# A change to a kernel

A Trainium2 kernel in Tile. Each change is traced through the code before it is run; then its result is given, and at the end why.

## The inputs

From the reference program:

~~~python
D_MODEL = 1024
BATCH = 1
SEQ = 2048
DEPTH = 1
D_INNER = D_MODEL
HEAD_DIM = 64
N_HEADS = D_INNER // HEAD_DIM
N_MIXERS = 2
GRID_W = 64
NA_ROWS = 8
NA_COLS = 16
NA_QBLOCK = 16
NA_KBLOCK = NA_QBLOCK + NA_COLS
DIL_PAIRS = ((128, 1), (512, 4), (2048, 16))
N_DIL_GROUPS = len(DIL_PAIRS)
RMS_EPS = 1e-6
NEG_INF = -1e30
kernel_name = "hybrid_natten_dilated_encoder"
_drawn_inputs = setup_inputs
def setup_inputs(seed: int = 0) -> dict:
    key = jax.random.key(seed)
    ks = jax.random.split(key, 10)
    f32 = jnp.float32
    n_in_a = 4 * D_INNER
    n_in_b = (3 * N_DIL_GROUPS + 1) * D_INNER
    return {
        "x": jax.random.normal(ks[0], (BATCH, SEQ, D_MODEL), f32),
        "norm_0": 1.0 + 0.02 * jax.random.normal(ks[1], (D_MODEL,), f32),
        "w_in_0": jax.random.normal(ks[2], (D_MODEL, n_in_a), f32) * D_MODEL ** -0.5,
        "rpb_0": 0.02 * jax.random.normal(ks[3], (N_HEADS, 2 * NA_ROWS - 1, 2 * NA_COLS - 1), f32),
        "w_out_0": jax.random.normal(ks[4], (D_INNER, D_MODEL), f32) * D_INNER ** -0.5,
        "norm_1": 1.0 + 0.02 * jax.random.normal(ks[5], (D_MODEL,), f32),
        "w_in_1": jax.random.normal(ks[6], (D_MODEL, n_in_b), f32) * D_MODEL ** -0.5,
        "w_out_1": jax.random.normal(ks[7], (D_INNER, D_MODEL), f32) * D_INNER ** -0.5,
        "norm_f": 1.0 + 0.02 * jax.random.normal(ks[8], (D_MODEL,), f32),
    }
def setup_inputs(seed=0):
    import zlib
    import numpy as np
    out = dict(_drawn_inputs(seed))
    spreads = {}
    factors = {'norm_0': 8.0, 'rpb_0': 24.106, 'norm_f': 8.985}
    for name, (base, spread) in spreads.items():
        noise = np.random.default_rng([zlib.crc32(name.encode()), seed]).standard_normal(out[name].shape)
        drawn = base * np.exp(spread * noise) if base else spread * noise
        out[name] = __import__('jax').numpy.asarray(drawn.astype(out[name].dtype))
    for name, factor in factors.items():
        out[name] = (out[name] * factor).astype(out[name].dtype)
    return out
~~~

## The kernel

This version passes the check below. Parts that the changes do not touch are left out, as marked.

~~~python
from contextlib import ExitStack
import numpy as np
import concourse.bass as bass
import concourse.tile as tile
from concourse import mybir
from concourse._compat import with_exitstack
from concourse.masks import make_identity
F32 = mybir.dt.float32
F32R = mybir.dt.float32r
BF16 = mybir.dt.bfloat16
I32 = mybir.dt.int32
AF = mybir.ActivationFunctionType
OP = mybir.AluOpType
PSUM = bass.MemoryType.PSUM
DRAM = bass.MemoryType.DRAM
S, D, H, HD = 2048, 1024, 16, 64
# ... lines 17 to 22 left out
RES_BUFS, RES_EARLY = 3, 1
# ... lines 24 to 27 left out
TAB_N = [(k1 - k0) * 24 for _, k0, k1 in TABLES]
# ... lines 29 to 48 left out
def build(ctx, tc, x, xr, xt, wg, tab, w_out, n0, nf, out):
# ... lines 50 to 57 left out
    wod = {f: dram.tile([128, 4, 2, 512], F32, name=f"wod{f}") for f in ("T1", "T2", "T3", "T4")}
# ... lines 59 to 61 left out
    one = ctx.enter_context(tc.tile_pool(name="one", bufs=1))
    xs = pool("xs", 32)
    wp = pool("wp", 8)
    raw = pool("raw", 6)
# ... lines 66 to 69 left out
    def vh(shape, dt, nm):
        if not vhalf:
            t = vp([128, 1024], dt, nm)
            vhalf.extend((t[:, :512], t[:, 512:]))
        return vhalf.pop(0)
# ... lines 75 to 79 left out
    ep = pool("ep", 2)
# ... lines 81 to 84 left out
    more = pool("more", 2)
    ev = pool("ev", 8)
    rbp = pool("rbp", 3)
# ... lines 88 to 91 left out
    z = ev([128, 512], BF16, "z")
    nc.vector.memset(z, 0.0)
    zp = bank(512, "zp")
    for _ in range(8):
        nc.tensor.matmul(zp, z[:, :128], z, start=True, stop=True)
    ident = one.tile([128, 128], F32, name="ident")
    make_identity(nc, ident)
# ... lines 99 to 101 left out
    rt = one.tile([128, 16], F32, name="rt")
    rth = one.tile([128, 8], F32, name="rth")
    g0 = one.tile([128, NK], F32, name="g0")
    accs = [one.tile([128, 512], F32, name=f"acc{i}") for i in range(2)]
    nc.scalar.dma_start(g0, n0)
    def rsqrt(y, m, n):
# ... lines 108 to 110 left out
        nc.vector.tensor_scalar(y.bitcast(I32), h, -1, 0x5F3759DF, op0=OP.mult, op1=OP.add)
        for _ in range(3):
            nc.gpsimd.tensor_tensor(a, y, y, OP.mult)
            nc.gpsimd.tensor_tensor(a, a, m, OP.mult)
            nc.gpsimd.tensor_scalar(a, a, -0.5, 1.5, op0=OP.mult, op1=OP.add)
            nc.gpsimd.tensor_tensor(y, y, a, OP.mult)
# ... lines 117 to 120 left out
    def load_item(it):
        kind, a, b = it
        t = raws[it] = raw([128, 512], F32, "raw")
# ... lines 124 to 128 left out
    def use_item(it):
        kind, a, b = it
        state["event"] = clock[0]
        t = raws.pop(it)
        if kind == "w":
# ... lines 134 to 137 left out
            split_to(wh[b][:, :, o:o + 256], wl[b][:, :, o:o + 256], t, None)
        else:
# ... lines 140 to 142 left out
            nc.vector.tensor_tensor(l, t, h.bitcast(F32), OP.subtract)
# ... lines 144 to 150 left out
    def stats(*cs):
        n = 4 * len(cs)
        m = tiny.tile([128, 8], F32, name="m")[:, :n]
        for i, c in enumerate(cs):
            ss = rows.pop(c)
            nc.vector.tensor_tensor(m[:, 4 * i:4 * i + 4], ss[:, 0:8:2], ss[:, 1:8:2], OP.add)
        nc.vector.tensor_scalar(m, m, 1.0 / D, EPS, op0=OP.mult, op1=OP.add)
        y = rt[:, 4 * cs[0]:4 * cs[0] + n]
        rsqrt(y, m, n)
        if cs[0] < 2:
            nc.gpsimd.tensor_scalar(rth[:, 4 * cs[0]:4 * cs[0] + n], y, 0.5, 1.0, op0=OP.mult, op1=OP.mult)
    dgs = {}
# ... lines 163 to 170 stand in the diff
    def spread_rstd(c):
        p = bank(512, "prb")
        h, l = dgs.pop(c)
        nc.tensor.matmul(p, onesr, h, start=True, stop=False)
        nc.tensor.matmul(p, onesr, l, start=False, stop=True)
        rb[c] = rbp([128, 512], F32, "rb")
        if c < 2:
            nc.scalar.activation(lay("k", rb[c]), of("k", p), AF.Copy)
        else:
            nc.scalar.activation(rb[c], p, AF.Copy)
    def reorder_rstd(c):
        t = rbp([128, 512], F32, "rb")
# ... lines 183 to 198 left out
    def load_ahead():
        while state["loaded"] < min(len(items), state["used"] + AHEAD):
            load_item(items[state["loaded"]])
            state["loaded"] += 1
    def consume(n, asked=False, turn=False):
        for _ in range(n):
# ... lines 205 to 214 left out
    def need(it):
        while it in items[state["used"]:]:
# ... lines 217 to 224 left out
    def store(key, lag, f):
        n = len(later)
        while n and later[n - 1][0] > clock[0] + lag:
            n -= 1
        later.insert(n, (clock[0] + lag, key, f))
    def due(n):
        clock[0] += n
        while later and later[0][0] <= clock[0]:
            later.pop(0)[2]()
    written = set()
    def must(*keys):
        assert all(k in written for k in keys), keys
        for n in range(len(later) - 1, -1, -1):
            if later[n][1] in keys:
                for _ in range(n + 1):
                    later.pop(0)[2]()
                break
    def evac(kind, hp, c, p, then):
        tmp = ev([128, 512], F32, "tmp")
        nc.vector.tensor_tensor(lay(kind, tmp), of(kind, p), lay(kind, rb[c]), OP.mult)
        then.append(lambda: give(kind, hp, c, tmp))
    def give(kind, hp, c, t, bank_=False):
        while sum(e[1][0] in "kqg" for e in later) > 1:
            later.pop(0)[2]()
        s = slice(c * 512, c * 512 + 512)
        written.add((kind, hp, c))
        to, at = (lambda o: lay(kind, o), of(kind, t)) if bank_ else (lambda o: o, t)
        if kind == "g":
            sg = ev([128, 512], F32, "sg")
            nc.scalar.activation(to(sg), at, AF.Tanh, scale=0.5)
            nc.vector.scalar_tensor_tensor(to(sg), to(sg), 1.0, at, op0=OP.add, op1=OP.mult)
            store(("g", hp, c), 12, lambda: nc.sync.dma_start(sgd[hp][:, s], sg))
            return
        if bank_:
            t = ev([128, 512], F32, kind)
            nc.scalar.activation(to(t), at, AF.Copy)
        store((kind, hp, c), 12, lambda: nc.sync.dma_start((qd if kind == "q" else kd)[hp][:, s], t))
    def evac_v(u, t, p):
        v = ev([128, 512], F32, "v")
        nc.scalar.activation(v, p, AF.Copy, scale=rth[:, t:t + 1] if t < 8 else 0.5)
        dst = vd[u].rearrange("h n d -> n h d")[t * 128:t * 128 + 128]
        written.add(("v", u, t))
        store(("v", u, t), 8, lambda: nc.sync.dma_start(dst, v.rearrange("p (h d) -> p h d", h=4)))
    order7 = (1, 6, 2, 7, 5, 4, 3)
# ... lines 269 to 281 stand in the diff
        def form(n, P):
            src = A[n, uses[P][0]]
            F[n, P] = t = wp([128, 2, 512], F32R, "f")
            split_to(t[:, 0], t[:, 1], src, HD ** -0.5 if us[n][0] == "q" else None)
        def sum_(n, f):
            a, b, o = {"S1": ("A21", "A22", OP.add), "S2": ("S1", "A11", OP.subtract),
                       "S3": ("A11", "A21", OP.subtract), "S4": ("A12", "S2", OP.subtract)}[f]
            A[n, f] = xp([128, 512], F32, "s") if f in ("S1", "S2") else A[n, {"S3": "A21", "S4": "A12"}[f]]
            nc.vector.tensor_tensor(A[n, f], A[n, a], A[n, b], o)
        def product(n, P):
# ... lines 292 to 295 left out
            x, t = X1[uses[P][1]], F.pop((n, P))
# ... lines 297 to 303 left out
        def keep(n):
            kind = us[n][0]
            U[n, 1] = ep([128, 512], F32, "p1")
            nc.scalar.activation(lay(kind, U[n, 1]), of(kind, B[n, 1]), AF.Copy)
        def add(n, i, P):
            kind = us[n][0]
            U[n, i] = xp([128, 512], F32, "u")
            nc.vector.tensor_tensor(lay(kind, U[n, i]), of(kind, B[n, P]), lay(kind, U[n, 1]), OP.add)
        def out_(n, a, c, P, u, then):
            kind, j = us[n]
            tmp = ev([128, 512], F32, "tmp")
            nc.vector.tensor_tensor(lay(kind, tmp), of(kind, B[n, P]), lay(kind, u), OP.add)
# ... lines 316 to 329 stand in the diff
            if f and n + 1 <= last:
                sum_(n + 1, f)
        def run():
            then = []
            for i, (n, P) in enumerate(seq):
                product(n, P)
                kind, j = us[n]
                now, then = then, []
                if P == 1:
                    keep(n)
                elif P == 6:
                    add(n, "2", 6)
                elif P == 2:
                    if c0 == 0:
                        evac(kind, 2 * j, c0, B[n, 2], then)
                    else:
                        then.append(lambda kind=kind, j=j, p=B[n, 2]: give(kind, 2 * j, c0, p, True))
                elif P == 7:
                    add(n, "3", 7)
                elif P == 5:
                    out_(n, 1, c0 + 1, 5, U[n, "3"], then)
                elif P == 4:
                    out_(n, 1, c0, 4, U[n, 1], then)
                elif P == 3:
                    out_(n, 0, c0 + 1, 3, U[n, "2"], then)
                for f in now:
                    f()
                ahead(i)
                also(n - last, i - 7 * n)
            for f in then:
                f()
        return ahead, run
# ... lines 362 to 364 left out
    def load_x(c0, f, k, to, cols=slice(0, 512)):
        r, c = int(f[1]) - 1, int(f[2]) - 1 + c0
        nc.sync.dma_start(to[:, cols], xt[(4 * r + k) * 128:(4 * r + k + 1) * 128, c * 512 + cols.start:c * 512 + cols.stop])
    def normed(f, c, k, t):
        nc.vector.scalar_tensor_tensor(t, t, gain(f, k), rb[c], op0=OP.mult, op1=OP.mult)
    def split_to(h, l, t, scale):
        if scale is None:
            nc.scalar.activation(h, t, AF.Copy)
            nc.vector.tensor_tensor(l, t, h.bitcast(F32), OP.subtract)
        else:
            nc.scalar.activation(h, t, AF.Copy, scale=scale)
            nc.vector.scalar_tensor_tensor(l, t, scale, h.bitcast(F32), op0=OP.mult, op1=OP.subtract)
    VR, W = {}, {}
    def load_v0(u, a, b, t=None, cols=slice(0, 512), by=nc.sync):
        key = u, a, b
        if key not in VR:
            VR[key] = t or raw([128, 512], F32, "raw")
        o = 512 * b
        by.dma_start(VR[key][:, cols], wg[KINDS["v"] + 2 * u + a, :, o + cols.start:o + cols.stop])
    def split_v(u, a, b, ks=(0, 1), by=None, fresh=True):
        t = VR[u, a, b].rearrange("p (k c) -> p k c", c=256)
        if ks[0] == 0 and (a == 0 if by is None else a == 1) and fresh:
# ... lines 387 to 389 left out
        if by is None:
            nc.scalar.activation(h, t[:, k], AF.Copy)
        else:
            by.tensor_copy(h, t[:, k])
        nc.vector.tensor_tensor(l, t[:, k], h.bitcast(F32), OP.subtract)
# ... lines 395 to 398 left out
    def values_of(X1, u, ts, ks):
        for t in ts:
            if ks[0] == 0:
                ps[t] = bank(512, "pv")
        for k in ks:
            x = X1["B%d%d" % (k // 4 + 1, ts[0] // 4 % 2 + 1)][k % 4]
            h, l = W[u, k // 2][0][:, k % 2], W[u, k // 2][1][:, k % 2]
            for m, (a, b) in enumerate(((x[0], h), (x[0], l), (x[1], h))):
                for t in ts:
# ... lines 408 to 417 left out
    def weights_ahead(k, i):
        b = RW.setdefault(k, {})
        if i == 0:
            t = mkp([128, 3, 512], F32, "raww")
            b.update(zip(("B11", "B12", "B21", "B22"), [t[:, j] for j in range(3)] + [lp([128, 512], F32, "raww")]))
# ... lines 423 to 425 left out
        if 3 <= i <= 6:
            to, x_, y_, o = (("B22", "B22", "B12", OP.subtract), ("B12", "B12", "B11", OP.subtract),
                             ("B11", "B11", "B22", OP.add), ("B21", "B21", "B11", OP.subtract))[i - 3]
            nc.vector.tensor_tensor(b[to], b[x_], b[y_], o)
        if 7 <= i <= 10:
            f, t = (("T2", b["B11"]), ("T3", b["B22"]), ("T1", b["B12"]), ("T4", b["B21"]))[i - 7]
            h, l = ev([128, 512], F32R, "wh"), t.bitcast(F32R)
            split_to(h, l, t, None)
            for m, v in enumerate((h, l)):
                written.add(("wo", k, f, m))
                store(("wo", k, f, m), 6, lambda m=m, v=v: nc.sync.dma_start(wod[f][:, k, m], v.bitcast(F32)))
    X2 = {}
    L2 = {}
    more_rows = {}
    def stage_one():
# ... lines 441 to 447 stand in the diff
              for f in ("B11", "B21", "B22")}
        spot = mkp([128, 3, 512], F32, "spot")
        land = {f: [p([128, 512], F32, "land") for _ in range(4)] for f, p in (("x22", xp), ("x11", vh))}
        land["x12"] = fours(kp, 2, F32)
        land["x12"] += fours(kp, 2, F32)
        sixth = sixths()
        land["x21"] = [spot[:, k] for k in range(3)] + [lp([128, 512], F32, "land")]
        row_at = [rbp([128, 512], F32, "row") for _ in range(3)]
        slots = places_of([(sp, 1)] * 2 + sixth + [(emp, 4)] * 2 + [(kp, 2)] * 2 + [(vh, 1)] * 2 + [(qp, 1)] * 2)
        def load(f, k):
            load_x(0, f, k, land[f][k])
        def split(f, t, k, scale=None):
            if f == "T4":
                X1.setdefault(f, []).append((xs([128, 512], F32R, "h"), xs([128, 512], F32R, "l")))
            elif f[0] == "T":
                X1.setdefault(f, []).append((next(slots), next(slots)))
            split_to(*X1[f][k], t, -1.0 if f == "T3" else scale and gain(scale, k))
        rows_in = {}
        def load_rows(*hs):
            for t, j in hs:
                rows_in[t, j] = row_at.pop(0)
                nc.sync.dma_start(rows_in[t, j], xr[t * 128:t * 128 + 128, 512 * j:512 * j + 512])
        def square_rows(*hs):
# ... lines 471 to 478 stand in the diff
            if m < 8 and i == 2:
                more_rows[m] = xp([128, 512], F32, "row"), xp([128, 512], F32, "row")
                for j in range(2):
                    nc.sync.dma_start(more_rows[m][j], xr[(8 + m) * 128:(9 + m) * 128, 512 * j:512 * j + 512])
            if m < 8 and i == 6:
                for j, t in enumerate(more_rows.pop(m)):
                    square(8 + m, j, t)
                if m in (3, 7):
                    stats(2 + m // 4)
            if (n, i) == (-3, 1):
                diagonal(2)
            if (n, i) == (-3, 3):
                spread_rstd(2)
            if (n, i) == (-3, 5):
                spot2 = mkp([128, 3, 512], F32, "spot")
                L2["x11"] = [spot2[:, k] for k in range(3)] + [lp([128, 512], F32, "land")]
                for k in range(4):
                    load_x(2, "x11", k, L2["x11"][k])
            if (n, i) == (-2, 2):
                L2["x21"] = [xp([128, 512], F32, "land") for _ in range(4)]
                for k in range(4):
                    load_x(2, "x21", k, L2["x21"][k])
# ... lines 501 to 503 left out
            if (n, i) == (-3, 4):
                diagonal(3)
            if n == 0:
                if i == 0:
                    for a, b in ((0, 0), (1, 0), (0, 1)):
                        load_v0(0, a, b)
                    X2["B11"] = [(xs([128, 512], F32R, "h"), xs([128, 512], F32R, "l")) for _ in range(4)]
                    for k in (0, 1):
                        split_to(*X2["B11"][k], L2["x11"][k], None)
                elif i == 1:
                    for a, b in ((1, 1), (0, 2), (1, 2)):
                        load_v0(0, a, b)
                    for k in (2, 3):
                        split_to(*X2["B11"][k], L2["x11"][k], None)
                    split_v(0, 0, 0)
                    split_v(0, 1, 0)
                elif i == 2:
                    X2["B21"] = [(xs([128, 512], F32R, "h"), xs([128, 512], F32R, "l")) for _ in range(4)]
                    split_v(0, 0, 1)
                elif i == 3:
                    split_v(0, 1, 1)
                    L2["x12"] = [vh([128, 512], F32, "land") for _ in range(4)]
                    for k in range(4):
                        load_x(2, "x12", k, L2["x12"][k])
                    for a in range(2):
                        load_v0(0, a, 3)
                elif i in (4, 5):
                    for k in (0, 1) if i == 4 else (2, 3):
                        split_to(*X2["B21"][k], L2["x21"][k], None)
                    if i == 5:
                        split_v(0, 0, 2)
# ... lines 535 to 541 stand in the diff
        nc.scalar.activation(onesr, ones, AF.Copy)
        load_v0(0, 1, 0, cols=parts_[0])
        load_x(0, "x11", 0, land["x11"][0], parts_[1])
        load_v0(0, 0, 0, cols=parts_[1])
        load_v0(0, 1, 0, cols=parts_[1])
        load("x11", 1)
        for b in (1, 2, 3):
# ... lines 549 to 555 left out
        for b in range(2):
            for a in range(2):
                load_v0(1, a, b)
                load_v0(1, a, b + 2)
                load("x12", 2 * b + a)
        for k in range(4):
            load("x22", k)
        halves_of = lambda c: [(4 * c + t, j) for t in range(4) for j in range(2)]
        U = {}
        blocks = {"A11": (0, 0), "A12": (0, 2), "A21": (1, 0), "A22": (1, 2)}
        places_v = {"S1": "A21", "S2": "A11", "S3": "A21", "S4": "A21"}
        WV_ = {}
# ... lines 568 to 570 left out
        def sum_v(f, *qs):
            x, y, o = {"S1": ("A21", "A22", OP.add), "S2": ("A21", "A11", OP.subtract),
                       "S3": ("A22", "A11", OP.subtract), "S4": ("A12", "A11", OP.subtract)}[f]
            for a, b in qs:
                nc.vector.tensor_tensor(raw_v(places_v[f], a, b), raw_v(x, a, b), raw_v(y, a, b), o)
        def form_v(f, b, as_=(0, 1)):
            if as_[0] == 0:
                WV_[f, b] = wp([128, 2, 512], F32R, "wh"), wp([128, 2, 512], F32R, "wl")
            for a in as_:
                t = raw_v(places_v.get(f, f), a, b).rearrange("p (k c) -> p k c", c=256)
                s = slice(a * 256, a * 256 + 256)
                split_to(WV_[f, b][0][:, :, s], WV_[f, b][1][:, :, s], t, None)
        bank_of = {1: 1, 2: 1, 3: 5, 6: 6, 7: 6, 4: 6, 5: 5}
        B = {}
        plan = []
        step = [0]
        def products_v(P, ts, ks):
            f = uses[P][0]
            for t in ts:
                if P == bank_of[P] and ks[0] == 0:
                    B[P, t] = bank(512, "pv")
                for k in ks:
                    x = X1[uses[P][1]][k]
                    h, l = (w[:, k % 2] for w in WV_[f, k // 2])
                    for m, (a, b) in enumerate(((x[0], h), (x[0], l), (x[1], h))):
                        while plan and plan[0][0] <= step[0]:
                            plan.pop(0)[1]()
                        nc.tensor.matmul(B[bank_of[P], t], a[:, t * 128:t * 128 + 128], b,
                                         start=P == bank_of[P] and k == 0 and m == 0, stop=k == 3 and m == 2,
                                         skip_group_check=True)
                        due(1)
                        step[0] += 1
        def send_v(u, t, v):
# ... lines 604 to 610 stand in the diff
            U[1, t] = xp([128, 512], F32, "u")
            nc.scalar.activation(U[1, t], B[1, t], AF.Copy)
        def add_v(to, P, t, x, made=None):
            U[to, t] = made or U[x, t]
            nc.vector.tensor_tensor(U[to, t], B[bank_of[P], t], U[x, t], OP.add)
        def t1(*ks):
            for k in ks:
                nc.vector.tensor_tensor(land["x12"][k], land["x12"][k], land["x11"][k], OP.subtract)
        def y1(*ks):
            for k in ks:
                T2[k] = ev([128, 512], F32, "y")
                nc.scalar.activation(T2[k], land["x12"][k], AF.Copy, scale=gain("x11", k))
        def less(to, x, *ks):
            for k in ks:
                t = land[x][k]
                nc.vector.scalar_tensor_tensor(T2[k] if to == "T2" else t, t, gain(x, k), T2[k], op0=OP.mult, op1=OP.subtract)
        T2 = {}
        spare = [ep([128, 512], F32, "u") for _ in range(2)] + [more([128, 512], F32, "u") for _ in range(2)]
        C11 = {}
        def cut(f, x, *ks):
            for k in ks:
                split(f, T2[k] if f == "T2" else land[x[:3]][k], k, x if f[0] == "B" else "x11" if f == "T1" else None)
        qs = [(a, b) for b in range(2) for a in range(2)]
        def at(n, f, *a):
            plan.append((n, lambda: f(*a)))
            plan.sort(key=lambda e: e[0])
        def copy_v(t):
            C11[t] = ev([128, 512], F32, "v")
# ... lines 639 to 702 stand in the diff
                for h in range(2):
                    for a in ((1, 0) if h == 0 else ()):
                        t = raw_v("A11", a, 0).rearrange("p (k c) -> p k c", c=256)
                        s = slice(a * 256, a * 256 + 256)
                        hi, lo = (w[:, :1, s] for w in WV_["A11", 0])
                        if a:
                            nc.vector.tensor_copy(hi, t[:, :1])
                        else:
                            split_to(*(t_[:, parts_[h]] for t_ in X1["B11"][0]), land["x11"][0][:, parts_[h]], gain("x11", 0))
                            nc.scalar.activation(hi, t[:, :1], AF.Copy)
                        nc.vector.tensor_tensor(lo, t[:, :1], hi.bitcast(F32), OP.subtract)
                    if h:
                        split_to(*(t_[:, parts_[h]] for t_ in X1["B11"][0]), land["x11"][0][:, parts_[h]], gain("x11", 0))
                    products_v(1, (2 * h, 2 * h + 1), (0,))
                continue
            for a in range(2):
                t = raw_v("A11", a, 0).rearrange("p (k c) -> p k c", c=256)
                s = slice(a * 256, a * 256 + 256)
                split_to(*(w[:, 1:, s] for w in WV_["A11", 0]), t[:, 1:], None)
            cut("B11", "x11", 1)
            products_v(1, range(4), (1,))
        products_v(1, range(4), (2, 3))
        products_v(2, range(4), (0, 1))
        products_v(2, range(4), (2, 3))
        for P in (5, 6, 7, 4, 3):
            products_v(P, range(4), (0,))
            products_v(P, range(4), (1,))
            products_v(P, range(4), (2, 3))
# ... lines 731 to 736 stand in the diff
        x22 = [xp([128, 512], F32, "land") for _ in range(4)]
        sixth = sixths()
        for k in range(4):
            load_x(2, "x22", k, x22[k])
        slots = {"T2": places_of([(emp, 4)] + [(kp, 2)] * 2),
                 "T3": places_of([(sp, 1)] * 2 + sixth),
                 "T4": places_of([(vh, 1)] * 4 + [(emp, 4)])}
        def also(n, i):
            if then:
                then.pop(0)()
            if -10 <= n < -2:
                weights_ahead(*divmod(7 * (n + 10) + i, 14))
            if (n, i) == (-1, 5):
                again = mkp([128, 3, 512], F32, "again")
                L2["x12"] = [again[:, k] for k in range(3)] + [lp([128, 512], F32, "again")]
                for k in range(4):
                    load_x(2, "x12", k, L2["x12"][k])
            if n == 0:
                if i == 0:
# ... lines 756 to 758 left out
                    for k in range(4):
                        normed("x12", 3, k, L2["x12"][k])
                if i in (1, 2, 3):
                    consume(1)
                if i == 4:
                    consume(1)
                    X2["B12"] = [(xs([128, 512], F32R, "h"), xs([128, 512], F32R, "l")) for _ in range(4)]
                if i in (4, 5):
                    for k in (0, 1) if i == 4 else (2, 3):
                        split_to(*X2["B12"][k], L2["x12"][k], None)
                if i in (5, 6):
                    consume(2)
        ahead, run = seven_products(units_two, 2, X2, also)
        def pair(u, ts, *do):
            for b in range(4):
                values_of(X2, u, ts, (2 * b, 2 * b + 1))
                if b < len(do):
                    do[b]()
        def both(*fs):
            return lambda: [f() for f in fs]
        def block(f, x, *ks):
            def g():
                if f not in X2:
                    X2[f] = [(xs([128, 512], F32R, "h"), xs([128, 512], F32R, "l")) for _ in range(4)]
                for k in ks:
                    normed(f, 3, k, x[k])
                    split_to(*X2[f][k], x[k], None)
# ... lines 786 to 790 left out
        def v(u, *ts):
            return lambda: [evac_v(u, t, ps[t]) for t in ts]
        def t123(*ks):
            def g():
                for k in ks:
                    a, b, c = x11[k], x12[k], x22[k]
                    e = nc.gpsimd if k == 3 else nc.vector
                    e.tensor_tensor(c, c, b, OP.subtract)
                    e.tensor_tensor(b, b, a, OP.subtract)
                    e.tensor_tensor(a, a, c, OP.add)
            return g
        def t4(*ks):
            def g():
                for k in ks:
                    nc.gpsimd.tensor_tensor(x21[k], x21[k], x11[k], OP.subtract)
            return g
        def form(f, x, *ks):
            def g():
                for k in ks:
                    h, l = next(slots[f]), next(slots[f])
                    X2.setdefault(f, []).append((h, l))
                    split_to(h, l, x[k], None)
            return g
        def t1(*ks):
            def g():
                for k in ks:
                    split_to(*X2["B12"][k], x12[k], None)
                X2["T1"] = X2["B12"]
            return g
# ... lines 820 to 829 stand in the diff
        for k in range(NK):
            for c in (2, 3):
                hh[k, c], hl[k, c] = X2["B%d%d" % (k // 4 + 1, c - 1)][k % 4]
    def values_left():
        for t in range(8, 16):
            c, o = t // 4, slice(t % 4 * 128, t % 4 * 128 + 128)
            p = bank(512, "pv")
# ... lines 837 to 840 left out
            for k in range(NK):
                if t >= 13 and ready["loaded"] < 2 and og_ready(ready["loaded"]):
# ... lines 843 to 848 left out
                for m, (x_, w_) in enumerate(((hh[k, c], h), (hh[k, c], l), (hl[k, c], h))):
# ... lines 850 to 920 left out
    def scores(i, between=None):
# ... lines 922 to 924 left out
        for C in cs:
# ... lines 926 to 929 left out
            for h, b in enumerate(FOURS[C % 2]):
# ... lines 931 to 937 left out
            got.append((C, pst))
        ST[i] = st = tiny.tile([128, 12], F32, name="st")
        for j, (C, pst) in enumerate(got):
# ... lines 941 to 951 left out
    def normalise(i):
        st = ST.pop(i)
        nc.vector.reciprocal(st[:, 8:12], st[:, 4:8])
        for j, C in enumerate(pairs[i][2]):
            for s in range(2):
# ... lines 957 to 959 left out
                else:
                    nc.gpsimd.tensor_scalar(X[i, C][s], X[i, C][s], st[:, o:o + 1], 1.0, op0=OP.mult, op1=OP.mult)
    def turns(m):
# ... lines 963 to 966 left out
        for j in range(3):
# ... lines 968 to 970 left out
            for s in range(2):
                for C in range(4):
                    for h in range(2):
# ... lines 974 to 976 left out
                        nc.tensor.transpose(to_, XF[2 * m + C // 2, C][s][q, j * k:j * k + k], ident[q, q])
# ... lines 978 to 981 left out
    def values(m):
# ... lines 983 to 985 left out
        vt = VT.pop((p, T))
        t = PT.pop(m).rearrange("p (s b q) -> p s b q", s=2, q=64)
        for C in range(4):
            X.pop((2 * m + C // 2, C))
            XF.pop((2 * m + C // 2, C))
# ... lines 991 to 997 left out
        og = ev([128, 512], F32, "og")
        nc.vector.tensor_tensor(og, o, SG.pop((p, T)), OP.mult)
# ... lines 1000 to 1003 left out
        def direct():
# ... lines 1005 to 1007 left out
            nc.vector.tensor_tensor(l, og[:, :256], h.bitcast(F32), OP.subtract)
# ... lines 1009 to 1012 left out
    def late_loads():
        for j in range(2):
            nc.sync.dma_start(accs[j], bass.AP(tensor=nf.tensor, offset=nf.offset + 512 * j,
                                               ap=[[0, 128], [1, 512]]))
            store(("nf", j), 40, lambda j=j: nc.scalar.activation(accs[j], accs[j], AF.Copy, scale=(0.5 * D) ** 0.5))
        late["nf"] = accs
    RES, G, Y = {}, {}, {}
    tiles = S // 256
# ... lines 1021 to 1028 left out
    def load_og(n):
        T, i = divmod(n, 4)
        must(*[("og", p, T) for p in range(NP) if slot(T, p) < parts(n)])
        if n == 1:
            G[n] = [ep([128, 4, 128], F32, "ograw") for _ in range(2)]
            for j, t in enumerate(G[n]):
# ... lines 1035 to 1040 left out
    def load_res(n, j):
        RES[n, j] = rbp([128, 512], F32, "xr")
        nc.sync.dma_start(RES[n, j], x[n * 128:n * 128 + 128, 512 * j:512 * j + 512])
    def split_og(n):
# ... lines 1045 to 1047 left out
        for j in range(2):
# ... lines 1049 to 1051 left out
            nc.vector.tensor_tensor(l[:, s], r, h[:, s].bitcast(F32), OP.subtract)
        G[n] = [(h[:, i], l[:, i]) for i in range(parts(n))]
        if parts(n) < NK:
            q = slice(n % 4 * 128, n % 4 * 128 + 128)
            G[n].append((LAST[n // 4][0][:, q], LAST[n // 4][1][:, q]))
    squared = [0]
    def add_rows(n, j, ps):
        xr = RES.pop((n, j))
# ... lines 1060 to 1062 left out
        y, st = (raw if j else ev)([128, 512], F32, "y"), Y[n][1]
        Y[n][0].append(y)
# ... lines 1065 to 1069 left out
    def finish(n):
# ... lines 1071 to 1076 left out
        def scale():
            for j in range(2):
                nc.vector.scalar_tensor_tensor(y[j], y[j], r, late["nf"][j], op0=OP.mult, op1=OP.mult)
# ... lines 1080 to 1086 left out
        else:
            roots.append((clock[0] + 8, n, root, scale, send))
    roots = []
    ended = [False]
    def run_roots():
        while roots and (roots[0][0] <= clock[0] or ended[0]):
            _, n, root, scale, send = roots.pop(0)
# ... lines 1094 to 1098 left out
    for k, (n, j) in enumerate(turns_):
        place.setdefault(n, k)
    ready = dict(loaded=0, split=0, res=RES_EARLY)
    late["loaded_at"] = {}
    def more_og():
        n = ready["loaded"]
        load_og(n)
        late["loaded_at"][n] = now()
        ready["loaded"] += 1
    def split_first(n):
        if ready["split"] == n < ready["loaded"] and whole(n):
            split_og(n)
            ready["split"] += 1
    split_run = [-1]
    def split_rows():
        n = ready["split"]
        if n < ready["loaded"] and "turn" in ready and place[n] <= ready["turn"] + (1 if split_run[0] == runs[0] else 3) and now() - late["loaded_at"][n] >= 40 and whole(n) \
                and sum(1 if len(g) == 2 else 2 for g in G.values()) <= 6:
            split_og(n)
            ready["split"] += 1
            split_run[0] = runs[0]
            return True
    def outputs():
        loaded_at = late["loaded_at"]
        def more_rows():
            load_res(*turns_[ready["res"]])
            ready["res"] += 1
        def ahead(k, i=0):
            n = ready["loaded"]
            if n < tiles and place[n] <= k + 4 and og_ready(n):
                more_og()
            if ready["res"] < min(squared[0] + RES_BUFS, k + 3, len(turns_)):
                more_rows()
            n = ready["split"]
            ready["turn"] = k
            if ended[0] and n < ready["loaded"] and place[n] <= k + 2 and now() - loaded_at[n] >= 28 and whole(n):
                split_og(n)
                ready["split"] += 1
        for k, (n, j) in enumerate(turns_):
            while n >= ready["loaded"]:
                ahead(k)
                if n >= ready["loaded"]:
                    yield None
            while n >= ready["split"]:
                while not whole(ready["split"]):
                    yield None
                split_og(ready["split"])
                ready["split"] += 1
            p = bank(512, "po")
            who = {slot(n // 4, q): q for q in range(NP)}
            for i in range(NK):
                gh, gl = G[n][i]
                q = who[i]
                while (q, j) not in woh:
# ... lines 1153 to 1161 left out
                ahead(k, i)
            while k >= ready["res"]:
# ... lines 1164 to 1169 left out
    def get4():
        return free4.pop(0) if free4 else wp([128, 1024], F32, "t4")
    def get2():
        if not free2 or grow and fed[0] >= 576:
            return grow.pop(0)([128, 512], F32, "t2")
        return free2.pop(0)
    WO = {}
    A, F, B, U, R, STF = {}, {}, {}, {}, {}, {}
# ... lines 1178 to 1183 left out
    def load_a(n, t=None):
# ... lines 1185 to 1188 left out
        A[n, "a"] = t.rearrange("p s c -> p (s c)")
        A[n, "A11"], A[n, "A12"] = (t[:, 4 * j:4 * j + 4].rearrange("p s c -> p (s c)") for j in range(2))
    def load_b(n, ts):
        T, i = 2 + n // 2, 2 * n % 4 + 1
        must(*[("og", p, T) for p in range(NP)])
        for j, t in enumerate(ts):
            A[n, "A2%d" % (j + 1)] = t
            nc.sync.dma_start(t.rearrange("p (s c) -> p s c", c=128), ogd[T][:, i, 4 * j:4 * j + 4])
    def row(n, a):
        return (8 + 2 * n + a) * 128
    def load_r(n, a, c):
        R[n, a, c] = t = get2()
        nc.sync.dma_start(t, x[row(n, a):row(n, a) + 128, 512 * c:512 * c + 512])
    def sum_a(n, f):
        a, b, o = {"S1": ("A21", "A22", OP.add), "S2": ("S1", "A11", OP.subtract),
                   "S3": ("A11", "A21", OP.subtract), "S4": ("A12", "S2", OP.subtract)}[f]
        A[n, f] = get2() if f in ("S1", "S2") else A[n, {"S3": "A21", "S4": "A12"}[f]]
        nc.vector.tensor_tensor(A[n, f], A[n, a], A[n, b], o)
    def form_a(n, P):
        F[n, P] = t = freer.pop(0) if freer else wp([128, 2, 512], F32R, "f")
        a = A[n, uses[P][0]]
        nc.scalar.activation(t[:, 0], a, AF.Copy)
        def low():
            nc.vector.tensor_tensor(t[:, 1], a, t[:, 0].bitcast(F32), OP.subtract)
            for v in {3: ("a",), 6: ("S2",), 5: ("S1",), 7: ("A21",), 4: ("A22",)}.get(P, ()):
# ... lines 1214 to 1216 left out
        if P in (1, 6, 5):
# ... lines 1218 to 1279 left out
    def evac_o(n, P):
# ... lines 1281 to 1296 left out
        elif P == 7:
# ... lines 1298 to 1301 left out
            waits.pop(n, lambda: None)()
# ... lines 1303 to 1346 left out
        def at(t, f, *a):
            store(("tail",), t, lambda: f(*a))
# ... lines 1349 to 1368 left out
        for n, P in order_t:
# ... lines 1370 to 1462 left out
def kernel(**inputs):
# ... lines 1464 to 1482 left out
    args = [nc.dram_tensor(f"in_{n}_dram", a.shape, mybir.dt.from_np(a.dtype), kind="ExternalInput").ap()
            for n, a in arrays.items()]
    args.append(nc.dram_tensor("out_0_dram", (S, D), F32, kind="ExternalOutput").ap())
# ... lines 1486 to 1490 left out
~~~

## The check

Each version is built for the chip and then run in the instruction-level simulator with its race detector on. The run must end, and the outputs must be finite and agree with the reference within bounds. A version can fail by a data race, a semaphore race, a deadlock, NaN or inf, wrong values, a read of memory that it has not written, or a refusal by the build. The simulator fills memory that was never written with NaN and refuses most reads of bytes that still belong to an earlier tile. Tile gives a tile its slot at its first write; tiles of one tag take their slots in the order in which the code first writes them, while other ready work may be reordered; a deadlock over slots is found when the kernel is built.

## Change 1, to the kernel above

~~~diff
--- before.py
+++ after.py
@@ -163,8 +163,8 @@
     def diagonal(c):
         dg = ev([128, 512], F32, "dg")
         for i in range(4):
-            nc.vector.tensor_scalar(dg[:, i * 128:(i + 1) * 128], ident, rt[:, 4 * c + i:4 * c + i + 1], None,
-                                    op0=OP.mult)
+            nc.gpsimd.tensor_scalar(dg[:, i * 128:(i + 1) * 128], ident, rt[:, 4 * c + i:4 * c + i + 1], 1.0,
+                                    op0=OP.mult, op1=OP.mult)
         dgs[c] = h, l = ev([128, 512], F32R, "dgh"), ev([128, 512], F32R, "dgl")
         nc.scalar.activation(h, dg, AF.Copy)
         nc.vector.tensor_tensor(l, dg, h.bitcast(F32), OP.subtract)
@@ -269,13 +269,13 @@
     uses = {1: ("A11", "B11"), 2: ("A12", "B21"), 3: ("S4", "B22"), 4: ("A22", "T4"),
             5: ("S1", "T1"), 6: ("S2", "T2"), 7: ("S3", "T3")}
     quarter = {"A11": 0, "A12": 1, "A21": 2, "A22": 3}
-    def seven_products(us, c0, X1, also):
+    def seven_products(us, c0, X1, also, lead=lambda i: 6, homes={}):
         seq = [(n, P) for n in range(len(us)) for P in order7]
         last = len(us) - 1
         A, F, B, U = {}, {}, {}, {}
         made = [0]
         def load_w(n, f):
-            A[n, f] = raw([128, 512], F32, "raw")
+            A[n, f] = homes.get((n, f)) or raw([128, 512], F32, "raw")
             k, j = us[n]
             b = 512 * quarter[f]
             nc.sync.dma_start(A[n, f], wg[KINDS[k] + j, :, b:b + 512])
@@ -316,14 +316,14 @@
             if c0 == 0:
                 nc.gpsimd.tensor_tensor(tmp, tmp, rb[c], OP.mult)
             then.append(lambda: give(kind, 2 * j + a, c, tmp))
-        def ahead(i, lead=6):
+        def ahead(i, more=0):
             n, j = divmod(i, 7)
             if j == 5 and n + 2 <= last:
                 for f in ("A21", "A22", "A11"):
                     load_w(n + 2, f)
             if j == 0 and n + 1 <= last:
                 load_w(n + 1, "A12")
-            while made[0] < len(seq) and made[0] <= i + lead:
+            while made[0] < len(seq) and made[0] <= i + lead(i) + more:
                 form(*seq[made[0]])
                 made[0] += 1
             f = {0: "S1", 1: "S2", 2: "S3", 4: "S4"}.get(j)
@@ -441,7 +441,7 @@
         us = [("k", j) for j in range(4)] + [(k, j) for j in range(4) for k in "qg"]
         for u, a, b in ((0, a, b) for b in range(4) for a in range(2)):
             VR[u, a, b] = xs([128, 512], F32, "raw")
-        for a, b in ((a, b) for b in range(3) for a in range(2)):
+        for a, b in ((a, b) for b in (2, 0, 1) for a in range(2)):
             VR[1, a, b] = raw([128, 512], F32, "raw")
         VR[1, 0, 3], VR[1, 1, 3] = accs
         X1 = {f: [(xs([128, 512], F32R, "h"), xs([128, 512], F32R, "l")) for _ in range(4)]
@@ -471,8 +471,11 @@
             for t, j in hs:
                 row_at.append(rows_in.pop((t, j)))
                 square(t, j, row_at[-1])
+        begun = []
         def also(n, i):
             m = n + len(us) - 1
+            if begun:
+                begun.pop(0)()
             if (m, i) == (4, 0):
                 reorder_rstd(0)
                 reorder_rstd(1)
@@ -535,7 +538,8 @@
                         split_v(0, 1, 2)
         norms = {(-2, 3): ("x11", 0), (-2, 5): ("x11", 1), (-1, 0): ("x11", 2), (-1, 1): ("x11", 3),
                  (-1, 3): ("x21", 0), (-1, 4): ("x21", 1), (-1, 5): ("x21", 2), (-1, 6): ("x21", 3)}
-        ahead, run = seven_products(us, 0, X1, also)
+        ahead, run = seven_products(us, 0, X1, also, lambda i: min(3 + max(i, 0) // 2, 6),
+                                    {(0, "A11"): accs[0], (0, "A12"): accs[1]})
         parts_ = slice(0, 256), slice(256, 512)
         load_v0(0, 0, 0, cols=parts_[0], by=nc.scalar)
         load_x(0, "x11", 0, land["x11"][0], parts_[0])
@@ -604,7 +608,10 @@
             dst = vd[u].rearrange("h n d -> n h d")[t * 128:t * 128 + 128]
             written.add(("v", u, t))
             store(("v", u, t), 8, lambda: nc.sync.dma_start(dst, v.rearrange("p (h d) -> p h d", h=4)))
-        def scaled(u, t, v):
+        def add_u3(t):
+            add_v(3, 7, t, 1, ev([128, 512], F32, "u3"))
+        def scaled(u, t, of_, i):
+            v = of_[i]
             nc.scalar.activation(v, v, AF.Copy, scale=rth[:, t:t + 1])
             send_v(u, t, v)
         def keep_v(t):
@@ -639,64 +646,72 @@
             nc.scalar.activation(C11[t], B[1, t], AF.Copy)
         def one_row(h):
             load_rows(h)
+        jobs = []
+        def job(ready, due_, ops, f, *a):
+            jobs.append((ready, due_, len(jobs), ops, f, a))
         at(12, form_v, "A11", 1)
         at(13, cut, "B11", "x11", 2, 3)
         for k in range(4):
-            at(14 + 6 * k, cut, "B21", "x21", k)
+            at(16 + 6 * k, cut, "B21", "x21", k)
         for b in range(2):
-            at(20 + 12 * b, form_v, "A12", b)
+            at(21 + 12 * b, form_v, "A12", b)
         for t in range(4):
             at(31 + 6 * t, keep_v, t)
             at(79 + 6 * t, copy_v, t)
-        for i, q in enumerate(qs):
-            at(46 + 4 * i, sum_v, "S1", q)
-            at(50 + 6 * i, t1, i)
-            at(66 + 8 * i, cut, "T1", "x12", i)
-            at(80 + 4 * i, sum_v, "S2", q)
-            at(60 + 8 * i, y1, i)
-            at(98 + 4 * i, less, "T2", "x22", i)
-            at(114 + 8 * i, cut, "T2", None, i)
-            at(150 + 4 * i, less, "T3", "x11", i)
-            at(140 + 4 * i, sum_v, "S3", q)
-            at(166 + 6 * i, cut, "T3", "x11_", i)
-            at(206 + 3 * i, sum_v, "S4", q)
-            at(184 + 4 * i, less, "T4", "x21", i)
-            at(200 + 6 * i, cut, "T4", "x21_", i)
-            at(258 + 5 * i, cut, "B22", "x22", i)
-        for b in range(2):
-            at(62 + 10 * b, form_v, "S1", b)
-            at(112 + 8 * b, form_v, "S2", b)
-            at(156 + 10 * b, form_v, "S3", b)
-            at(216 + 9 * b, form_v, "A22", b)
-            at(256 + 9 * b, form_v, "S4", b)
+        by = (0, 12, 24, 27)
+        for P, f, x, src, ready in ((5, "T1", t1, "x12", 46), (6, "T2", less, "x22", 84), (7, "T3", less, "x11", 130),
+                                    (4, "T4", less, "x21", 130)):
+            start = {5: 96, 6: 144, 7: 192, 4: 240}[P] - 12
+            for k in range(4):
+                d = start + by[k]
+                if f == "T1":
+                    job(ready, d - 5, 1, t1, k)
+                    job(ready, d, 1, cut, f, src, k)
+                    job(ready, d + 1, 0, y1, k)
+                else:
+                    job(ready, d - 5, 1, less, f, src, k)
+                    job(ready, d, 1, cut, f, src, k)
+        for P, f, start in ((5, "S1", 84), (6, "S2", 132), (7, "S3", 180), (4, "A22", 228), (3, "S4", 276)):
+            for b in range(2):
+                d = start + 24 * b
+                if f != "A22":
+                    job(46, d - 9, 1, sum_v, f, (0, b))
+                    job(46, d - 6, 1, sum_v, f, (1, b))
+                job(46, d, 2, form_v, f, b)
+        for k in range(4):
+            job(46, 276 + by[k], 1, cut, "B22", "x22", k)
         for t in range(4):
-            at(175 + 6 * t, lambda t=t: add_v(2, 6, t, 1, spare[t]))
-            at(223 + 6 * t, lambda t=t: add_v(3, 7, t, 1, ev([128, 512], F32, "u3")))
-            at(225 + 6 * t, lambda t=t: add_v(3, 5, t, 3))
-            at(271 + 6 * t, lambda t=t: add_v(1, 4, t, 1))
-            at(319 + 6 * t, lambda t=t: add_v(2, 3, t, 2))
-            at(266 + 4 * t, lambda t=t: scaled(0, t, C11[t]))
-            at(276 + 10 * t, lambda t=t: scaled(1, t, U[1, t]))
-            at(280 + 4 * t, lambda t=t: scaled(1, 4 + t, U[3, t]))
-            at(321 + 6 * t, lambda t=t: scaled(0, 4 + t, U[2, t]))
+            job(175 + 6 * t, 160 + 6 * t, 1, add_v, 2, 6, t, 1, spare[t])
+            job(223 + 6 * t, 200 + 6 * t, 1, add_u3, t)
+            job(225 + 6 * t, 280 + 3 * t, 1, add_v, 3, 5, t, 3)
+            job(271 + 6 * t, 310 + 8 * t, 1, add_v, 1, 4, t, 1)
+            job(276 + 4 * t, 276 + 4 * t, 0, scaled, 0, t, C11, t)
+            job(280 + 4 * t, 290 + 4 * t, 0, scaled, 1, 4 + t, U, (3, t))
         hs = halves_of(0) + halves_of(1)
         for i, h in enumerate(hs):
             at(100 + 8 * i, load_rows, h)
             at(122 + 8 * i, square_rows, h)
-        at(262, stats, 0, 1)
-        at(276, ahead, -9, -1)
-        at(280, ahead, -8, -1)
-        at(284, diagonal, 0)
-        at(290, ahead, -7, -1)
-        at(294, ahead, -6, -1)
-        at(298, diagonal, 1)
-        at(302, ahead, -5)
-        at(306, lambda: spread_rstd(0))
-        at(310, ahead, -4)
-        at(317, lambda: spread_rstd(1))
-        at(318, ahead, -3)
-        at(324, ahead, -2)
-        at(331, ahead, -1)
+        job(262, 262, 1, stats, 0, 1)
+        at(250, ahead, -9)
+        job(272, 276, 0.7, diagonal, 0)
+        job(276, 290, 0.7, diagonal, 1)
+        job(280, 284, 0, ahead, -8)
+        job(282, 304, 1, ahead, -7)
+        job(286, 308, 1, ahead, -6)
+        job(292, 322, 1, ahead, -5)
+        job(300, 326, 2, ahead, -3)
+        job(314, 328, 1, ahead, -2)
+        job(320, 334, 1, ahead, -1)
+        cursor = 60
+        while jobs:
+            ready = [e for e in jobs if e[0] <= cursor]
+            if not ready:
+                cursor = min(e[0] for e in jobs)
+                continue
+            e = min(ready, key=lambda e: e[1:3])
+            jobs.remove(e)
+            at(cursor, e[4], *e[5])
+            cursor += 2.8 * e[3]
         for k in range(2):
             if k == 0:
                 WV_["A11", 0] = wp([128, 2, 512], F32R, "wh"), wp([128, 2, 512], F32R, "wl")
@@ -731,6 +746,9 @@
         while plan:
             plan.pop(0)[1]()
         VR.clear()
+        begun.extend([lambda: [spread_rstd(0)] + [add_v(2, 3, t, 2) for t in (0, 1)],
+                      lambda: [spread_rstd(1)] + [add_v(2, 3, t, 2) for t in (2, 3)]]
+                     + [lambda t=t: scaled(*t) for t in [(1, t, U, (1, t)) for t in range(4)] + [(0, 4 + t, U, (2, t)) for t in range(4)]])
         run()
     def stage_two():
         x12, x11, x21 = L2["x12"], L2["x11"], L2["x21"]
@@ -820,10 +838,10 @@
         pair(0, (8, 9), both(w(0, 3), lambda: spread_rstd(3)), block("B12", x12, 0, 1), block("B12", x12, 2, 3),
              block("B22", x22, 0, 1))
         pair(0, (10, 11), both(v(0, 8, 9), block("B22", x22, 2, 3)), both(t123(0), t123(3)), t123(1), t123(2))
-        pair(0, (12, 13), v(0, 10, 11), form("T3", x22, 0, 1), both(form("T3", x22, 2, 3), lambda: ahead(-9, -1)),
+        pair(0, (12, 13), v(0, 10, 11), form("T3", x22, 0, 1), both(form("T3", x22, 2, 3), lambda: ahead(-9, -7)),
              form("T2", x11, 0, 1))
-        pair(0, (14, 15), both(v(0, 12, 13), form("T2", x11, 2, 3), lambda: ahead(-8, -1)), lambda: ahead(-7, -1),
-             both(lambda: ahead(-6, -1), lambda: ahead(-5), t1(0, 1)), both(lambda: ahead(-4), lambda: ahead(-3), lambda: ahead(-2)))
+        pair(0, (14, 15), both(v(0, 12, 13), form("T2", x11, 2, 3), lambda: ahead(-8, -7)), lambda: ahead(-7, -7),
+             both(lambda: ahead(-6, -7), lambda: ahead(-5), t1(0, 1)), both(lambda: ahead(-4), lambda: ahead(-3), lambda: ahead(-2)))
         ahead(-1)
         then = [both(v(0, 14, 15), t1(2, 3)), both(t4(0, 1, 2, 3), form("T4", x21, 0)), form("T4", x21, 1, 2), form("T4", x21, 3)]
         run()
~~~

### Trace

1. Hunks in order.
 - `diagonal`: four `tensor_scalar` writes of `dg` (pool `ev`) move from VectorE to GpSimd, with a second multiply by 1.0.
 - `seven_products`: gains `lead` and `homes`. `load_w` may use a home instead of a `raw` tile.
 - `ahead`: its form bound becomes `i + lead(i) + more`.
 - `VR[1, a, b]`: `raw` tiles created in b order 2, 0, 1.
 - `also`: pops a closure from `begun` on each call.
 - Stage one call: lead `min(3 + max(i, 0) // 2, 6)`; homes `accs[0]` and `accs[1]` for unit 0's A11 and A12.
 - `add_u3`, `scaled`: renamed or re-argued.
 - Timetable: the values phase becomes a greedy `jobs` list from cursor 60, 2.8 steps per op.
 - `begun`: carries `spread_rstd(0/1)`, `add_v(2, 3, …)` and eight `scaled` calls into `run()`.
 - Stage two: `ahead(…, -1)` becomes `ahead(…, -7)`.

2. `diagonal` on GpSimd. `dg`, `ident` and `rt` are all SBUF, so the rule in the Trainium skill's PSUM page that GpSimd cannot touch PSUM is not met. `ident * rt * 1.0` is the same value. Closed.

3. Product steps. Each k costs 4·3 = 12 steps. P1 takes 0–47, P2 48–95, P5 96–143, P6 144–191, P7 192–239, P4 240–287, P3 288–335. Within each product from P5 on, k = 0, 1, 2, 3 first appear at +0, +12, +24, +27, matching `by`.

4. Greedy schedule, first trips. At 60 the lowest due is `sum_v S1 (0,0)` (75); 62.8 `S1 (1,0)`; 65.6 `t1 0`; 68.4 `cut T1 0`; 71.2 `form_v S1 0` (two ops); 76.8 `y1 0` and `t1 1`; 79.6 `cut T1 1`. The second `form_v S1` falls at 96.4 and `cut T1 3` at 102. P5 needs them at 120 and 123. Closed.

5. Middle. `sum_v S2` b0 at 104.8 and 107.6, after `sum_v S1` b0 has written the A21 place that it reads; b1 at 127.2 and 130. `form_v S2` at 116 and 141.2, needed at 144 and 168. `form_v S3` at 160.8 and 197.2, needed at 192 and 216. `cut T3 3` at 202.8, needed at 219. Within each f the cuts stay in k order, so `X1[f][k]` indexes correctly.

6. Does each mid-accumulation read of bank 6 precede the next product's matmul? `add_v(2, 6, t)` lands at 177.6, 183.2, 188.8, 194.4; P7 first touches those banks at 192, 195, 198, 201. `add_u3` lands at 225.2, 230.8, 236.4, 244.8; P4 first touches them at 240, 243, 246, 249. P6 and P7 have finished each t by the ready times `175 + 6 * t` and `223 + 6 * t`. Closed, tightest at 244.8 against 249.

7. Last trips. `form_v A22` at 211.2 and 239.2; `cut T4 3` at 247.6; `form_v S4` at 256 and 290.7 (needed at 288 and 312); `cut B22 3` at 299.1 (needed at 315); `stats` at 264.4, `diagonal(0)` at 272.8. `add_v(3, 5, t)` at 267.2 to 280.4, before P3 touches bank 5 at 288 + 3t. Closed.

8. Is `accs[0]` overwritten while it holds A22 of the values? `VR[1, 0, 3], VR[1, 1, 3] = accs`, and by `blocks` A22 starts at (1, 2), so its b = 1 half is `accs`; `raw_v` itself is left out. The last read is `form_v A22 1` at 239.2. `at(250, ahead, -9)` gives `divmod(-9, 7)` = (-2, 5) and loads A11; `ahead(-7)` at 301.9 loads A12. Both follow the last reader, and Tile orders the write after the read. Closed.

9. `begun`. `rb[0]` is written after product index 0, and `evac` for P = 2 is index 2; `rb[1]` is written after index 1, and `out_` for P = 5 is index 4. `add_v(2, 3, t)` reads bank 5, still held. `keep(0)` wants an `ep` slot while `spare[0]` and `spare[1]` hold both; their release goes through `add_v`, `scaled` and a store, none needing the new `ep` tile, so there is no cycle. The `ev` tiles of `diagonal` wait on `scaled` stores, which need no `ev` tile. Closed.

10. `ahead` in stage one, call by call. The calls are -9, -8, -7, -6, -5, -3, -2, -1; -4 is gone. For negative i, `lead(i)` is 3 and `more` is 0, so the bound is i + 3.
 - -9: loads A21, A22, A11 of unit 0. Bound -6, no form.
 - -8: bound -5, nothing.
 - -7 (j = 0): loads A12, then `sum_(0, "S1")`. Bound -4.
 - -6 (j = 1): S2. Bound -3.
 - -5 (j = 2): S3. Bound -2.
 - -3 (j = 4): bound 0, so `form(0, 1)` only; then `sum_(0, "S4")`.
 - -2: bound 1, `form(0, 6)`.
 - -1: bound 2, `form(0, 2)`.

11. Does `sum_(0, "S4")` destroy anything still to be formed? `sum_` sets `A[n, f] = … A[n, {"S3": "A21", "S4": "A12"}[f]]`, so S4 goes into the A12 tile, here `accs[1]`: `accs[1] = A12 - S2`. `order7 = (1, 6, 2, 7, 5, 4, 3)` puts P = 2 at index 2, and `uses[2]` is `("A12", "B21")`. `form` reads `src = A[n, uses[P][0]]`, which is `A[0, "A12"]`, the same tile. The form comes two `ahead` calls after the overwrite.

12. Could the cursor order put -1 before -3? -3 sits at 318.7, -2 at 324.3, -1 at 329.9. Even in another order `made[0]` would advance by bound. Before: the lead of 6 formed indices 0 to 2 by `ahead(-4)` (bound 2), ahead of S4 at -3. Now the bound at -3 is 0, so index 2 is certainly late. Tile's dependency tracking follows the written order, so `form(0, 2)` deterministically splits S4 instead of A12.

13. Other units. Unit 1's S4 is summed at i = 4, bound 4 + 5 = 9 = index 2 of unit 1, so A12 is formed just before. From i = 6 the lead is 6. Stage two keeps the default lead 6: `ahead(-4)` has bound 2, and the -7 offsets at -9 to -6 only postpone forms. Only stage one's unit 0 is hit.

14. Size. Unit 0 is `("k", 0)`. Its P = 2 result goes through `evac(kind, 2 * j, c0, …)`: the keys of head pair 0 for the first 512 tokens. (A12 - S2)·B21 replaces A12·B21; S2 is A21 + A22 - A11, built from weights of the same spread, so these keys change by their own order of magnitude. All numbers stay finite.

15. Weighing. The regreeded values phase holds its deadlines, the `accs` homes are written after their last reader, and no slot cycle appears. The certain fault is the shortened lead: A12 of unit 0 becomes S4 before its form. It causes no race and no unwritten read, because the ordering is clean and the tile is written. The forecast is wrong key values for two heads, and attention outputs outside the bounds.

Verdict before the run: it gives wrong values (chance of passing: 5 in 100).

### Result

The version deadlocked.

~~~text
DeadlockException: Deadlock detected!
Tile dg_833 (needed by I-834, InstTensorScalarPtr from kernel.py::166) is waiting for a slot of tag 'ev' of pool 'ev' (bufs=8); all of that tag's slots are held by u3_722, u3_731, u3_744, u3_761, v_422, v_435, v_446, v_463.
If the tiles on a line above must be live at the same time, raise bufs= for their tag or give some of them another tag.
  line 1504, in kernel: with tile.TileContext(nc) as tc:
~~~

## Trying a fix

`dg_833` is the first tile of `diagonal(0)`. The four `v` tiles are the `C11` copies and the four `u3` tiles come from `add_u3`: eight, all of `ev`. The greedy list puts `diagonal(0)` at 272.8, while `scaled(0, t, C11, t)` is ready only from 276, and the `u3` ones from 280; previously the `C11` calls came from 266, before the diagonal at 284. So every releasing store is written behind the blocked tile and its ScalarE copy. The repair tried here puts enough stores before each diagonal. The same shape shows in `begun`: `keep(0)` wants `ep` before `spare[0]` and `spare[1]` are finished, and the `xp` tiles `U[1, t]` likely overstay too. Steps 10 and 11 rightly found another fault: S4 replaces A12 before `form(0, 2)`.

~~~diff
--- before.py
+++ after.py
@@ -686,5 +686,5 @@
             job(225 + 6 * t, 280 + 3 * t, 1, add_v, 3, 5, t, 3)
             job(271 + 6 * t, 310 + 8 * t, 1, add_v, 1, 4, t, 1)
-            job(276 + 4 * t, 276 + 4 * t, 0, scaled, 0, t, C11, t)
+            job(266, 266 + t, 0, scaled, 0, t, C11, t)
             job(280 + 4 * t, 290 + 4 * t, 0, scaled, 1, 4 + t, U, (3, t))
         hs = halves_of(0) + halves_of(1)
@@ -694,11 +694,11 @@
         job(262, 262, 1, stats, 0, 1)
         at(250, ahead, -9)
-        job(272, 276, 0.7, diagonal, 0)
-        job(276, 290, 0.7, diagonal, 1)
+        job(280, 280, 0.7, diagonal, 0)
+        job(294, 304, 0.7, diagonal, 1)
         job(280, 284, 0, ahead, -8)
         job(282, 304, 1, ahead, -7)
         job(286, 308, 1, ahead, -6)
         job(292, 322, 1, ahead, -5)
-        job(300, 326, 2, ahead, -3)
+        job(300, 326, 2, ahead, -3, 2)
         job(314, 328, 1, ahead, -2)
         job(320, 334, 1, ahead, -1)
@@ -747,7 +747,12 @@
             plan.pop(0)[1]()
         VR.clear()
-        begun.extend([lambda: [spread_rstd(0)] + [add_v(2, 3, t, 2) for t in (0, 1)],
+        for t in range(2):
+            add_v(2, 3, t, 2)
+            scaled(0, 4 + t, U, (2, t))
+        for t in range(4):
+            scaled(1, t, U, (1, t))
+        begun.extend([lambda: spread_rstd(0),
                       lambda: [spread_rstd(1)] + [add_v(2, 3, t, 2) for t in (2, 3)]]
-                     + [lambda t=t: scaled(*t) for t in [(1, t, U, (1, t)) for t in range(4)] + [(0, 4 + t, U, (2, t)) for t in range(4)]])
+                     + [lambda t=t: scaled(0, 4 + t, U, (2, t)) for t in (2, 3)])
         run()
     def stage_two():
~~~

The `C11` calls fall at 267.2 and their stores by 276, before `diagonal(0)` at 281.2; `diagonal(1)` at about 300 follows the first `u3` stores. Bound 2 at `ahead(-3)` forms A12 before S4, with three `f` tiles beside the four of S4 in the eight `wp` slots. Both `ep` spares finish before `run()`. The remaining `form_v` and `cut` calls keep their deadlines. The risk lies in left-out users of `xp`, `more` and the banks, so passing is likely but not certain. Chance of passing: 77 in 100.

The patched version passed the check.

The pass confirms that the patch cures the refusal and the early S4 overwrite together; no hunk ran alone, and no chip ran it. The `ep` and `xp` waits were never shown to deadlock, and `xp` was a guess at left-out lines. "Both `ep` spares finish before `run()`" is false: their `scaled` calls precede it, but their stores have lag 8 and are likely issued inside it. Two of the `add_v(2, 3, ...)` calls and six of the eight `scaled` calls move out of `begun` and stand before `run()`, so that part of the change is given up.

## Why change 1 failed

The deciding rule is that a slot comes back only after the last use of its tile, the delayed `dma_start` of `send_v` included. The message shows that the build carried no such later use past the blocked first write. Why it did not is not printed. Before the change the stores due at about 274, 278 and 282 stood ahead of `diagonal` at 284: three slots for `dg`, `dgh` and `dgl`.

The second fault has its own rule. Tile orders accesses as they are written, so a form written after an in-place sum splits the sum. The lead of 6 had protected A12.

On a chip. The build stops while the instructions are being ordered, so no program exists and nothing reaches a chip.

The trace in hindsight. Step 9 went wrong: "The `ev` tiles of `diagonal` wait on `scaled` stores, which need no `ev` tile." It names the wait and closes it on the lack of a data cycle, assuming that later releases would be carried forward. No step counted live `ev` tiles at 272.8, although `ev = pool("ev", 8)`, the four `copy_v` and the four `add_u3` calls were printed. The ready values of `scaled` and the lag of 8 were printed as well, and the removed timetable shows the stores that used to come first.

Step 9 closes the `ep` wait of `keep(0)` by the same argument. The build stopped first and the patched version no longer has that order, so no run tests it. Step 15's "no slot cycle appears" repeats the error.

Steps 10 to 12 and 14 hold: they found S4 overwriting A12 before `form(0, 2)`. The wrong values themselves were never run. The patched version forms A12 in `ahead(-3, 2)`, before the sum.

To carry over. When a timetable is reordered, count the live tiles of each shared tag at every new allocation, and check that enough last uses, delayed stores included, are written in the code before it. Other ready work may be reordered, so a last use written later need not end in a deadlock, but the lack of a data cycle does not show that the build will bring it forward; here it did not. When a lead is shortened, check each in-place overwrite against the form that still reads the old tile.
